# A change to a kernel

A Trainium2 kernel in raw Bass. Each change is traced through the code before it is run; then its result is given, and at the end why.

## The inputs

From the reference program:

~~~python
D_MODEL = 1024
BATCH = 1
SEQ = 256
DEPTH = 1
GRID_W = 64
CTX_LEN = 256
N_MIXERS = 2
MIXER_NA = 0
MIXER_CONV = 1
N_HEADS = 16
HEAD_DIM = D_MODEL // N_HEADS
WIN_ROWS = 8
WIN_COLS = 16
CONV_WIDTH = 31
N_EXPERTS = 32
TOP_K = 4
D_EXPERT = D_MODEL
SWIGLU_LIMIT = 7.0
SWIGLU_ALPHA = 1.702
EXPERT_BLOCK = 256
NORM_EPS = 1e-6
kernel_name = "hybrid_natten_conformer_moe_diffusion_block"
_drawn_inputs = setup_inputs
def setup_inputs(seed: int = 0) -> dict:
    key = jax.random.key(seed)
    ks = jax.random.split(key, 24)
    d, e, f = D_MODEL, N_EXPERTS, D_EXPERT
    n_na = len(range(MIXER_NA, DEPTH, N_MIXERS))
    n_conv = len(range(MIXER_CONV, DEPTH, N_MIXERS))
    nrm = lambda k, shp, s: jax.random.normal(k, shp, jnp.float32) * s
    return {
        'x': nrm(ks[0], (BATCH, SEQ, d), 1.0),
        'c': nrm(ks[1], (BATCH, d), 1.0),
        'ctx': nrm(ks[2], (BATCH, CTX_LEN, d), 1.0),
        'c_ctx': nrm(ks[3], (d,), 1.0),
        'w_ada': nrm(ks[4], (DEPTH, d, 6 * d), 0.5 * d ** -0.5),
        'b_ada': nrm(ks[5], (DEPTH, 6 * d), 0.01),
        'norm_g': 1.0 + nrm(ks[6], (DEPTH, 4, d), 0.1),
        'w_qkv': nrm(ks[7], (n_na, d, 3 * d), d ** -0.5),
        'w_o': nrm(ks[8], (n_na, d, d), d ** -0.5),
        'rpb': nrm(ks[9], (n_na, N_HEADS, 2 * WIN_ROWS - 1, 2 * WIN_COLS - 1), 0.1),
        'w_pw1': nrm(ks[10], (n_conv, d, 2 * d), d ** -0.5),
        'b_pw1': nrm(ks[11], (n_conv, 2 * d), 0.01),
        'w_dw': nrm(ks[12], (n_conv, CONV_WIDTH, d), CONV_WIDTH ** -0.5),
        'b_dw': nrm(ks[13], (n_conv, d), 0.01),
        'cn_g': 1.0 + nrm(ks[14], (n_conv, d), 0.1),
        'cn_b': nrm(ks[15], (n_conv, d), 0.01),
        'w_pw2': nrm(ks[16], (n_conv, d, d), d ** -0.5),
        'b_pw2': nrm(ks[17], (n_conv, d), 0.01),
        'w_router': nrm(ks[18], (DEPTH, d, e), d ** -0.5),
        'b_router': nrm(ks[19], (DEPTH, e), 0.01),
        'w_gu': nrm(ks[20], (DEPTH, e, d, 2 * f), d ** -0.5),
        'b_gu': nrm(ks[21], (DEPTH, e, 2 * f), 0.01),
        'w_down': nrm(ks[22], (DEPTH, e, f, d), f ** -0.5),
        'b_down': nrm(ks[23], (DEPTH, e, d), 0.01),
    }
def setup_inputs(seed=0):
    import zlib
    import numpy as np
    out = dict(_drawn_inputs(seed))
    spreads = {}
    factors = {'rpb': 3.64, 'b_router': 2.826, 'b_gu': 8.0, 'b_down': 8.0}
    for name, (base, spread) in spreads.items():
        noise = np.random.default_rng([zlib.crc32(name.encode()), seed]).standard_normal(out[name].shape)
        drawn = base * np.exp(spread * noise) if base else spread * noise
        out[name] = __import__('jax').numpy.asarray(drawn.astype(out[name].dtype))
    for name, factor in factors.items():
        out[name] = (out[name] * factor).astype(out[name].dtype)
    return out
~~~

## The kernel

This version passes the check below. Parts that the changes do not touch are left out, as marked.

~~~python
from contextlib import ExitStack
import concourse.bass as bass
from concourse import mybir
F32 = mybir.dt.float32
BF16 = mybir.dt.bfloat16
I32 = mybir.dt.int32
U32 = mybir.dt.uint32
ALU = mybir.AluOpType
ACT = mybir.ActivationFunctionType
AX = mybir.AxisListType
P = 128
D = 1024
KC = D // P
SEQ = 256
CTX = 256
TT = SEQ // P
TA = (SEQ + CTX) // P
KEYS = SEQ + CTX
HEADS = 16
HD = D // HEADS
GRID_W = 64
WIN_ROWS, WIN_COLS = 8, 16
RPB_R, RPB_C = 2 * WIN_ROWS - 1, 2 * WIN_COLS - 1
ROWS = SEQ // GRID_W
BROWS = ROWS + 2
E = 32
TOPK = 4
EPS = 1e-6
LIMIT = 7.0
ALPHA = 1.702
MASKED = -1e30
SLOTS = 32
PARTS = P // SLOTS
PW = D // PARTS
PC = PW // P
BLOCKS = E + TOPK * SEQ // SLOTS
BANK = 512
GU = 2 * D
UNIT = GU
UNITS = 12
UC = D // P
RING = 4
def build(nc, x, c_cols, ctx, w_ada, b_ada_cols, b_ada, norm_cols, norm_g, w_qkv, w_o, rpb,
          w_router, b_router, w_gu, b_gu, w_down, b_down, out):
    with ExitStack() as stack:
        def sb(name, shape, dt=F32):
            return stack.enter_context(nc.sbuf_tensor(name, shape, dt))
        def sem(name):
            return stack.enter_context(nc.semaphore(name))
        psum = stack.enter_context(nc.psum_tensor("psum", [P, 8, BANK], F32))
        warena = sb("warena", [P, 2 * 6 * UNIT])
        dn0 = KC * UNIT
        ada_slot = [warena[:, k * UNIT:(k + 1) * UNIT] for k in range(KC)]
        q_words = KC * BANK
        qkv_at = [dn0, dn0 + q_words] + [b * q_words for b in range(4)]
        qkv_blk = [warena[:, a:a + q_words].rearrange("p (k n) -> p k n", k=KC) for a in qkv_at]
        bias0 = 3 * KC * D - HEADS * BROWS * GRID_W
        bias = warena[:, bias0:].rearrange("p (h r w) -> p h r w", h=HEADS, r=BROWS)
        bada_rows = warena[:, bias0 - D:bias0]
        wo_sb = warena[:, 0:KC * D].rearrange("p (k n) -> p k n", k=KC)
        parena = sb("parena", [P, 14 * D])
        hT = parena[:, 0:4 * D].rearrange("p (k n) -> p k n", k=KC)
        xn = parena[:, 4 * D:8 * D].rearrange("p (t n) -> p t n", t=TA)
        kT = parena[:, 4 * D:8 * D].rearrange("p (k n) -> p k n", k=KC)
        v_sb = parena[:, 8 * D:12 * D].rearrange("p (t n) -> p t n", t=TA)
        qT = parena[:, 12 * D:14 * D].rearrange("p (k n) -> p k n", k=KC)
        oT = parena[:, 2 * D:4 * D].rearrange("p (k n) -> p k n", k=KC)
        acc = parena[:, 12 * D:14 * D].rearrange("p (t n) -> p t n", t=TT)
        h2T = parena[:, 2 * D:4 * D].rearrange("p (k n) -> p k n", k=KC)
        bd_sb = parena[0:E, 12 * D:13 * D]
        eq, geq = (parena[:, 13 * D + i * 256:13 * D + (i + 1) * 256]
                   .rearrange("p (t k e) -> p t k e", t=TT, k=TOPK) for i in range(2))
        x_sb = sb("x_sb", [P, TT, D])
        h2 = sb("h2", [P, TT, D])
        ctx_sb = h2
        ring2 = h2[:].rearrange("p t n -> p (t n)")
        g2_row = sb("g2_row", [P, D])
        work = sb("work", [P, 6 * D])
        g1_row, sh2_row, a2_row = (work[:, i * D:(i + 1) * D] for i in range(3))
        ada_acc = work[:, 3 * D:4 * D]
        ada_rows = work[:, 3 * D:3 * D + BANK]
        ring = [ring2[:, 0:D], ring2[:, D:2 * D], work[:, 4 * D:5 * D], work[:, 5 * D:6 * D]]
        probs = [work[:, (3 + i) * D:(4 + i) * D].rearrange("p (t n) -> p t n", t=TT) for i in range(2)]
        square = work[:, 5 * D:6 * D]
        scaled = work[:, 3 * D:5 * D].rearrange("p (t n) -> p t n", t=TT)
        probsT = [a.rearrange("p (k n) -> p k n", k=TA) for a in (work[:, 5 * D:6 * D], parena[:, 0:D])]
        xg_sb, gate_sb, up_sb, sig_sb, hid_sb, y_sb = (work[:, i * BANK:i * BANK + PW] for i in range(6))
        xgT, hidT = (work[:, i * BANK:i * BANK + PW].rearrange("p (c q s) -> p c q s", c=PC, q=PARTS)
                     for i in (6, 7))
        sel = work[:, 8 * BANK:8 * BANK + TT * SLOTS].rearrange("p (t s) -> p t s", t=TT)
        sel_gate = work[:, 9 * BANK:9 * BANK + TT * P].rearrange("p (t q s) -> p t q s", t=TT, q=PARTS)
        selT = work[:, 10 * BANK:10 * BANK + SEQ]
        bgu_raw = ring2[0:3 * E, :]
        bgu3 = sb("bgu3", [3 * E, GU], BF16)
        expert_no = sb("expert_no", [3 * E, 1])
        pick = sb("pick", [3 * E, SLOTS], BF16)
        wr_sb = sb("wr_sb", [P, KC, E])
        br_sb = sb("br_sb", [P, E])
        ident = sb("ident", [P, P])
        flip = sb("flip", [P, P])
        before = sb("before", [P, P])
        ones = sb("ones", [P, P])
        slot_no = sb("slot_no", [P, SEQ])
        c_sb = sb("c_sb", [P, KC, 2])
        csig = sb("csig", [P, KC, 2])
# ... lines 106 to 134 left out
        x_in, ctx_in, consts_in, tables_in, rows_in, bias_in, wo_in, out_done = (
            sem(n) for n in ("x_in", "ctx_in", "consts_in", "tables_in", "rows_in", "bias_in", "wo_in", "out_done"))
        ada_in = [sem(f"ada_in{k}") for k in range(KC)]
        qkv_in = [sem(f"qkv_in{b}") for b in range(6)]
        ring_in = [sem(f"ring_in{r}") for r in range(RING)]
        bada_in, bdown_in = sem("bada_in"), sem("bdown_in")
        const_ready, bias_masked = sem("const_ready"), sem("bias_masked")
        csig_ready, silu_ready = sem("csig_ready"), sem("silu_ready")
        squares, vars_ready, std_ready, rstd_ready, xn_ready = (
            sem(n) for n in ("squares", "vars_ready", "std_ready", "rstd_ready", "xn_ready"))
        ada_used, ada_ready, a1_ready = sem("ada_used"), sem("ada_ready"), sem("a1_ready")
        xT_ps, xT_dve, xT_act, hT_dve, hT_act = (
            sem(n) for n in ("xT_ps", "xT_dve", "xT_act", "hT_dve", "hT_act"))
        proj_ps, proj_sb = sem("proj_ps"), sem("proj_sb")
        ada_step, ada_sum_ps, rows_ready = sem("ada_step"), sem("ada_sum_ps"), sem("rows_ready")
        scores_ps, negmax_ready, probs_ready = sem("scores_ps"), sem("negmax_ready"), sem("probs_ready")
        probsT_ps, probsT_sb, pv_ps, rsum_ready = (
            sem(n) for n in ("probsT_ps", "probsT_sb", "pv_ps", "rsum_ready"))
        oT_ready, attn_out_ps, norm_ready = sem("oT_ready"), sem("attn_out_ps"), sem("norm_ready")
        bgu_in, bgu_step, adaT_ps, ada_rows_ps, ada_rows_sb = (
            sem(n) for n in ("bgu_in", "bgu_step", "adaT_ps", "ada_rows_ps", "ada_rows_sb"))
        res_step, x1_ready, h2_ready = sem("res_step"), sem("x1_ready"), sem("h2_ready")
        h2T_ps, h2T_dve, h2T_act, logits_ps = sem("h2T_ps"), sem("h2T_dve"), sem("h2T_act"), sem("logits_ps")
        route_step = sem("route_step")
        route, top_exp, member_ready, gates_ready, pos_ps = (
            sem(n) for n in ("route", "top_exp", "member_ready", "gates_ready", "pos_ps"))
        gatesT_ps, gatesT_sb, bdown_ps, blocks_ready = (
            sem(n) for n in ("gatesT_ps", "gatesT_sb", "bdown_ps", "blocks_ready"))
# ... lines 163 to 173 left out
        N_CONST = 12
        COUNTED = UNITS - 2
        XG_SEL, TURN, GATE_UP, YB, COMB = 0, 1, 2, 3, 4
        xg_at, selT_at = psum[:, XG_SEL, 0:PW], psum[:, XG_SEL, PW:PW + SEQ]
        turn_at, y_at = psum[:, TURN, 0:PW], psum[:, YB, 0:PW]
        def unit_at(third, u):
            third, n = (third + u // 6) % 3, u % 6
            arena = parena if third == 2 else warena
            base = 0 if third == 2 else third * 6 * UNIT
            return arena[:, base + n * UNIT:base + (n + 1) * UNIT]
        def load_unit(sp, e, third, u):
            ex = bass.ds(e, 1)
            if u < KC:
                src = w_gu[ex, u * P:(u + 1) * P, :].rearrange("o p n -> (o p) n")
                dst = unit_at(third, u)
            else:
                f = 2 * (u - KC)
                src = w_down[ex, f * P:(f + 2) * P, :].rearrange("o (c p) n -> (o p) c n", c=2)
                dst = unit_at(third, u).rearrange("p (c n) -> p c n", c=2)
            sp.dma_start(dst, src).then_inc(unit_in[u], 16)
        def wait_unit_used(sp, u, blocks):
            if u == KC - 1:
                sp.wait_ge(gu_ps, blocks)
            elif u == UNITS - 1:
                sp.wait_ge(y_ps, blocks)
            else:
                sp.wait_ge(units_used, COUNTED * blocks + (u + 1 if u < KC else u))
        @block.sync
        def _(sp):
# ... lines 203 to 205 left out
            sp.dma_start(x_sb[:], x[0].rearrange("(t p) n -> p t n", p=P)).then_inc(x_in, 16)
            sp.dma_start(ctx_sb[:], ctx[0].rearrange("(t p) n -> p t n", p=P)).then_inc(ctx_in, 16)
            for k in range(KC):
                sp.dma_start(ada_slot[k], w_ada[0, k * P:(k + 1) * P, 0:2 * D]).then_inc(ada_in[k], 16)
            wq = w_qkv[0].rearrange("(k p) n -> p k n", p=P)
            for b in range(6):
                if b >= 2:
                    sp.wait_ge(ada_used, 2 * (b - 1))
                sp.dma_start(qkv_blk[b], wq[:, :, b * BANK:(b + 1) * BANK]).then_inc(qkv_in[b], 16)
            sp.wait_ge(proj_ps, 8)
            for i in range(4):
                sp.dma_start(bada_rows[32 * i:32 * i + 1, :], b_ada[0:1, (2 + i) * D:(3 + i) * D]).then_inc(bada_in, 16)
            for a in range(2):
                for r in range(BROWS):
                    row = WIN_ROWS - 1 - 2 - a + r
                    src = bass.AP(tensor=rpb.tensor, offset=row * RPB_C + WIN_COLS - 1 - (GRID_W - 1),
                                  ap=[[1, GRID_W], [RPB_R * RPB_C, HEADS], [1, GRID_W]])
                    sp.dma_start(bias[GRID_W * a:GRID_W * (a + 1), :, r, :], src).then_inc(bias_in, 16)
            sp.dma_start(wr_sb[:], w_router[0].rearrange("(k p) e -> p k e", p=P)).then_inc(tables_in, 16)
            sp.dma_start(br_sb[:], b_router.to_broadcast([P, E])).then_inc(tables_in, 16)
            sp.wait_ge(proj_ps, 16)
            sp.dma_start(wo_sb, w_o[0].rearrange("(k p) n -> p k n", p=P)).then_inc(wo_in, 16)
            sp.wait_ge(proj_ps, 24)
            for u in range(4, KC):
                load_unit(sp, 0, 0, u)
            sp.wait_ge(rows_ready, 4)
            for part in range(3):
                sp.dma_start(bgu_raw[part * E:(part + 1) * E, :], b_gu).then_inc(bgu_in, 16)
            sp.wait_ge(scores_ps, HEADS)
            for u in range(KC, UNITS):
                load_unit(sp, 0, 0, u)
            sp.wait_ge(attn_out_ps, TT)
            sp.dma_start(bd_sb, b_down[0]).then_inc(bdown_in, 16)
            for u in range(4):
                load_unit(sp, 0, 0, u)
            for u in (0, 2, 3, 4, 5, 1):
                if u == 1:
                    sp.wait_ge(logits_ps, 1)
                sp.wait_ge(unit_in[u], 16)
                load_unit(sp, 1, 2, u)
            def load_expert(e, third, units):
                before_last = sp.value_load(first_block[0:1, bass.ds(e - 1, 1)], min_val=0, max_val=BLOCKS)
                last = sp.value_load(first_block[0:1, bass.ds(e, 1)], min_val=1, max_val=BLOCKS)
                for u in units:
                    if u < 6:
                        wait_unit_used(sp, u + 6, before_last)
                    else:
                        wait_unit_used(sp, u - 6, last)
                    sp.wait_ge(unit_in[u], landed)
                    load_unit(sp, e, third, u)
                sp.reg_add(landed, landed, 16)
# ... lines 257 to 268 left out
        def _(pool):
            made = 0
            def make(ins):
                nonlocal made
                made += 1
                ins.then_inc(const_ready, 1)
                pool.wait_ge(const_ready, made)
            make(pool.memset(ident[:], 0.0))
            make(pool.memset(flip[:], 0.0))
# ... lines 278 to 292 left out
            for i in range(4 * KC):
                cb, k = i // KC, i % KC
                if i == 0:
                    pool.wait_ge(xn_ready, TA)
                    pool.wait_ge(ada_used, KC - 1)
                if i >= RING:
                    last = i - RING
                    pool.wait_ge(ada_step, (KC + 1) * (last // KC) + last % KC + 1)
                pool.dma_start(ring[i % RING], w_ada[0, k * P:(k + 1) * P, (2 + cb) * D:(3 + cb) * D]) \
                    .then_inc(ring_in[i % RING], 16)
                if i == RING - 1:
                    for n, row in ((1, g1_row), (2, a2_row), (3, g2_row[:])):
                        pool.dma_start(row, norm_g[0, n:n + 1, :].to_broadcast([P, D])).then_inc(rows_in, 16)
            pool.wait_ge(bias_in, 16 * 2 * BROWS)
            for a in range(2):
                tab = bias[GRID_W * a:GRID_W * (a + 1)].rearrange("p h r w -> p (h r) w")
# ... lines 309 to 311 left out
                pool.affine_select(out=lo, in_=lo, compare_op=ALU.is_ge, fill=MASKED,
                                   base=WIN_COLS // 2 - (GRID_W - 1), pattern=[[0, HEADS * BROWS], [1, n]],
                                   channel_multiplier=1).then_inc(bias_masked, 1)
                pool.wait_ge(bias_masked, 2 * a + 1)
                pool.affine_select(out=hi, in_=hi, compare_op=ALU.is_ge, fill=MASKED,
                                   base=GRID_W - 1 + WIN_COLS // 2 - 1 - WIN_COLS,
                                   pattern=[[0, HEADS * BROWS], [-1, n]],
                                   channel_multiplier=-1).then_inc(bias_masked, 1)
                pool.wait_ge(bias_masked, 2 * a + 2)
            pool.wait_ge(bgu_in, 48)
            split = 0
            def part_of(ins):
                nonlocal split
                split += 1
                ins.then_inc(bgu_step, 1)
                pool.wait_ge(bgu_step, split)
            part_of(pool.tensor_copy(bgu3[:], bgu_raw))
            part_of(pool.tensor_tensor(bgu_raw, bgu_raw, bgu3[:], ALU.subtract))
            part_of(pool.tensor_copy(bgu3[E:2 * E, :], bgu_raw[E:2 * E, :]))
            third = slice(2 * E, 3 * E)
            part_of(pool.tensor_copy(bgu3[third, :], bgu_raw[third, :]))
            part_of(pool.tensor_tensor(bgu_raw[third, :], bgu_raw[third, :], bgu3[third, :], ALU.subtract))
            part_of(pool.tensor_copy(bgu3[third, :], bgu_raw[third, :]))
        @block.tensor
        def _(pe):
            pe.wait_ge(const_ready, N_CONST)
            pe.wait_ge(silu_ready, 2)
            def turn_tokens(k):
                if k == 0:
                    pe.wait_ge(xn_ready, TA)
                if k >= 4:
                    pe.wait_ge(xT_dve if k % 2 == 0 else xT_act, k // 2 - 1)
                for t in range(TA):
                    mm = pe.transpose(psum[:, k % 4, t * P:(t + 1) * P], xn[:, t, k * P:(k + 1) * P], ident[:])
                mm.then_inc(xT_ps, 1)
# ... lines 347 to 359 left out
            turn_tokens(KC - 1)
            def ada_sum(cb):
                pe.wait_ge(ada_step, (KC + 1) * (cb + 1))
                if cb >= 1:
                    pe.wait_ge(rows_ready, cb)
                for h in range(2):
                    mm = pe.matmul(psum[:, 6 + h, :], ones[:], ada_acc[:, h * BANK:(h + 1) * BANK],
                                   start=True, stop=True)
                mm.then_inc(ada_sum_ps, 1)
            for n in range(24):
                part, i = n // 8, n % 8
                blk = n // 4
                if n % 4 == 0:
                    pe.wait_ge(qkv_in[blk], 16)
                if n >= 4:
                    pe.wait_ge(proj_sb, n - 3)
                if n == 8:
                    pe.wait_ge(hT_dve, KC)
                    pe.wait_ge(hT_act, KC)
                w = qkv_blk[blk]
                for k in range(KC):
                    if n == 0:
                        pe.wait_ge(hT_dve if k % 2 == 0 else hT_act, k // 2 + 1)
                    if part < 2:
                        j = n % 4
                        width = SEQ if part == 0 else KEYS
                        mm = pe.matmul(psum[:, n % 4, 0:width], w[:, k, j * P:(j + 1) * P], hT[:, k, 0:width],
                                       start=(k == 0), stop=(k == KC - 1))
                    else:
                        t = n % 4
                        mm = pe.matmul(psum[:, n % 4, :], hT[:, k, t * P:(t + 1) * P], w[:, k, :],
                                       start=(k == 0), stop=(k == KC - 1))
                mm.then_inc(proj_ps, 1)
                if n in (13, 16, 19, 22):
                    ada_sum((13, 16, 19, 22).index(n))
            def scores(h):
                j, r = h // 2, HD * (h % 2)
                if h < 2:
                    pe.wait_ge(proj_sb, 24)
                    pe.wait_ge(bias_masked, 4)
                else:
                    pe.wait_ge(probs_ready, 2 * (h - 1))
                for t in range(TT):
                    s = psum[:, 2 * (h % 2) + t, :]
                    pe.matmul(s[:, 0:KEYS], qT[r:r + HD, j, t * P:(t + 1) * P], kT[r:r + HD, j, :],
                              start=True, stop=False)
                    mm = pe.matmul(s[:, 0:SEQ], flip[:],
                                   bias[:, h, 2 - 2 * t:2 - 2 * t + ROWS, :].rearrange("p r w -> p (r w)"),
                                   start=False, stop=True)
                mm.then_inc(scores_ps, 1)
            def turn_probs(h):
                pe.wait_ge(norm_ready, h + 1)
                if h >= 1:
                    pe.wait_ge(probsT_sb, h)
                for k in range(TA):
                    for t in range(TT):
                        o = (k % 2) * SEQ + t * P
                        mm = pe.transpose(psum[:, 4 + k // 2, o:o + P], probs[h % 2][:, t, k * P:(k + 1) * P], ident[:])
                mm.then_inc(probsT_ps, 1)
            def values(j):
                pe.wait_ge(probsT_sb, 2 * j + 2)
                if j < 2:
                    pe.wait_ge(rows_ready, 4)
                else:
                    pe.wait_ge(oT_ready, j - 1)
                for k in range(TA):
                    for o in range(2):
                        h = 2 * j + o
                        mm = pe.matmul(psum[o * HD:(o + 1) * HD, 6 + j % 2, 0:SEQ], v_sb[:, k, h * HD:(h + 1) * HD],
                                       probsT[o][:, k, :], start=(k == 0), stop=(k == TA - 1))
                mm.then_inc(pv_ps, 1)
# ... lines 431 to 446 left out
            for k in range(KC):
                if k >= 4:
                    pe.wait_ge(h2T_dve if k % 2 == 0 else h2T_act, k // 2 - 1)
                for t in range(TT):
                    mm = pe.transpose(psum[:, k % 4, t * P:(t + 1) * P], h2[:, t, k * P:(k + 1) * P], ident[:])
                mm.then_inc(h2T_ps, 1)
            pe.wait_ge(h2T_dve, KC // 2)
            pe.wait_ge(h2T_act, KC // 2)
            pe.wait_ge(tables_in, 16 * 2)
            for t in range(TT):
                for k in range(KC):
# ... lines 458 to 464 left out
            pe.matmul(psum[:, 5, 2 * E:3 * E], ones[:], member[:, 0, :], start=True, stop=False)
            pe.matmul(psum[:, 5, 2 * E:3 * E], ones[:], member[:, 1, :], start=False, stop=True).then_inc(pos_ps, 1)
            pe.wait_ge(gates_ready, TT)
            for t in range(TT):
# ... lines 469 to 476 left out
            mm.then_inc(bdown_ps, 1)
            def part_rows(q):
                return slice(q * SLOTS, (q + 1) * SLOTS)
            def combine(g, t, bank=COMB):
                if t == 0:
                    pe.wait_ge(y_ready, g + 1)
                    pe.wait_ge(selT_sb, g + 1)
                if bank == COMB:
                    pe.wait_ge(comb_taken, 2 * g + t + 2)
                for q in range(PARTS):
                    mm = pe.matmul(psum[:, bank + q, 0:PW], selT[part_rows(q), t * P:(t + 1) * P],
                                   y_sb[part_rows(q), :], start=True, stop=True)
                mm.then_inc(comb_ps, 1)
# ... lines 490 to 492 left out
            gate_up = psum[:, GATE_UP, :].rearrange("p (b n) -> p b n", b=2)
            def gate_and_up(rows, q):
                return rows.rearrange("p (b n) -> p b n", b=2)[:, :, q * PW:(q + 1) * PW]
            def expert(e, third):
# ... lines 497 to 499 left out
                with pe.Fori(g_first, g_end) as g:
# ... lines 501 to 506 left out
                    for t in range(TT):
                        for q in range(PARTS):
                            mm = pe.matmul(xg_at[part_rows(q), :], sel[:, t, :],
                                           h2[:, t, q * PW:(q + 1) * PW], start=(t == 0), stop=(t == TT - 1))
                    mm.then_inc(xg_ps, 1)
                    combine(g, 0)
                    pe.wait_ge(xg_sb_ready, g + 1)
                    for c in range(PC):
                        mm = pe.transpose(turn_at[:, c * P:(c + 1) * P], xg_sb[:, c * P:(c + 1) * P], ident[:])
                    mm.then_inc(xgT_ps, 1)
                    for q in range(PARTS):
                        pe.matmul(gate_up[part_rows(q)], pick[:], gate_and_up(bgu3[:], q), start=True, stop=False)
                    pe.wait_ge(xgT_sb, g + 1)
                    for k in range(KC):
                        pe.wait_ge(unit_in[k], 16 * e + 16)
                        for q in range(PARTS):
                            mm = pe.matmul(gate_up[part_rows(q)], xgT[:, k % PC, k // PC, :],
                                           gate_and_up(unit[k], q), start=False, stop=(k == KC - 1))
                        mm.then_inc(units_used if k < KC - 1 else gu_ps, 1)
                    combine(g, 1)
                    pe.wait_ge(swiglu, 4 * g + 4)
# ... lines 528 to 551 left out
        def _(act):
            act.wait_ge(consts_in, 48)
            act.activation(csig[:], c_sb[:], ACT.Sigmoid).then_inc(csig_ready, 1)
            for t in range(TA):
# ... lines 556 to 562 left out
                act.activation(square, src, ACT.Square, accum_out=ss[:, t:t + 1]).then_inc(squares, 1)
            def deviation(n, lo, hi):
                act.wait_ge(vars_ready, n)
                act.activation(std[:, lo:hi], var[:, lo:hi], ACT.Sqrt).then_inc(std_ready, 1)
            deviation(1, 0, TA)
            for k in range(1, KC, 2):
                act.wait_ge(xT_ps, k + 1)
                act.copy(hT[:, k, :], psum[:, k % 4, :]).then_inc(xT_act, 1)
            act.wait_ge(xT_act, KC // 2)
            act.wait_ge(a1_ready, 2)
            for v in range(2):
                for k in range(1, KC, 2):
                    half = hT[:, k, v * SEQ:(v + 1) * SEQ]
                    act.activation(half, half, ACT.Identity, bias=ada[:, k, v:v + 1],
                                   scale=a1[:, k, v:v + 1]).then_inc(hT_act, 1)
            for n in range(24):
                part, i = n // 8, n % 8
                act.wait_ge(proj_ps, n + 1)
                if part == 0:
                    ins = act.activation(qT[:, i, :], psum[:, n % 4, 0:SEQ], ACT.Copy, scale=HD ** -0.5)
                elif part == 1:
                    ins = act.copy(kT[:, i, :], psum[:, n % 4, :])
                else:
                    ins = act.copy(v_sb[:, i % 4, (i // 4) * BANK:(i // 4 + 1) * BANK], psum[:, n % 4, :])
                ins.then_inc(proj_sb, 1)
            def take_heads(j):
                act.wait_ge(pv_ps, j + 1)
                act.copy(oT[:, j, :], psum[:, 6 + j % 2, 0:SEQ]).then_inc(oT_ready, 1)
            for h in range(HEADS):
                act.wait_ge(negmax_ready, h + 1)
                if h < 2:
                    act.wait_ge(rows_ready, 4)
                else:
                    act.wait_ge(probsT_ps, h - 1)
                for t in range(TT):
                    act.activation(probs[h % 2][:, t, :], psum[:, 2 * (h % 2) + t, :], ACT.Exp,
                                   bias=negmax[:, h, t:t + 1],
                                   accum_out=psumexp[:, h, t:t + 1]).then_inc(probs_ready, 1)
                if h >= 3 and h % 2 == 1:
# ... lines 602 to 614 left out
            for k in range(1, KC, 2):
                act.wait_ge(h2T_ps, k + 1)
                act.copy(h2T[:, k, :], psum[:, k % 4, 0:SEQ]).then_inc(h2T_act, 1)
            act.wait_ge(route, 1)
            for t in range(TT):
# ... lines 620 to 627 left out
            with act.Fori(0, E) as e:
                g_first = act.value_load(first_block[0:1, bass.ds(e, 1)], min_val=0, max_val=BLOCKS)
                g_end = act.value_load(first_block[0:1, bass.ds(e + 1, 1)], min_val=1, max_val=BLOCKS)
                with act.Fori(g_first, g_end) as g:
                    act.wait_ge(xg_ps, g + 1)
                    act.copy(xg_sb, xg_at).then_inc(xg_sb_ready, 1)
                    act.wait_ge(xgT_ps, g + 1)
                    act.copy(xgT, turned).then_inc(xgT_sb, 1)
                    act.wait_ge(swiglu, 4 * g + 1)
                    act.activation(sig_sb, gate_sb, ACT.Sigmoid, scale=ALPHA).then_inc(sig_ready, 1)
                    act.wait_ge(hidT_ps, g + 1)
                    act.copy(hidT, turned).then_inc(hidT_sb, 1)
                    act.wait_ge(y_ps, g + 1)
                    act.copy(y_sb, y_at).then_inc(y_ready, 1)
            for t in range(TT):
                act.wait_ge(fin_step, t + 1)
# ... lines 644 to 647 left out
        def _(dve):
            def inverse_deviation(n, n_squares, lo, hi):
                dve.wait_ge(squares, n_squares)
                dve.tensor_scalar(var[:, lo:hi], ss[:, lo:hi], 1.0 / D, EPS, ALU.mult, ALU.add).then_inc(vars_ready, 1)
                dve.wait_ge(std_ready, n)
                dve.reciprocal(rstd[:, lo:hi], std[:, lo:hi]).then_inc(rstd_ready, 1)
                dve.wait_ge(rstd_ready, n)
            dve.memset(silu[:], 0.0).then_inc(silu_ready, 1)
# ... lines 656 to 662 left out
            def take_tokens(k):
                dve.wait_ge(xT_ps, k + 1)
                dve.tensor_copy(hT[:, k, :], psum[:, k % 4, :]).then_inc(xT_dve, 1)
            for k in range(0, KC - 2, 2):
                take_tokens(k)
# ... lines 668 to 676 left out
            dve.scalar_tensor_tensor(out=a1[:], in0=ada[:, KC:2 * KC, :], scalar=1.0,
                                     in1=ng0[:].unsqueeze(2).to_broadcast([P, KC, 2]),
                                     op0=ALU.add, op1=ALU.mult).then_inc(a1_ready, 1)
            dve.wait_ge(a1_ready, 2)
            dve.wait_ge(xT_dve, KC // 2)
            for v in range(2):
                for k in range(0, KC, 2):
                    half = hT[:, k, v * SEQ:(v + 1) * SEQ]
                    dve.tensor_scalar(half, half, a1[:, k, v:v + 1], ada[:, k, v:v + 1],
                                      ALU.mult, ALU.add).then_inc(hT_dve, 1)
            step = 0
            for cb in range(4):
                for k in range(KC):
                    i = cb * KC + k
                    dve.wait_ge(ring_in[i % RING], 16 * (i // RING + 1))
                    if k == 0:
                        if cb >= 1:
                            dve.wait_ge(ada_sum_ps, cb)
                        ins = dve.tensor_scalar(ada_acc, ring[i % RING], silu[:, k, 0:1], None, ALU.mult)
                    else:
                        dve.wait_ge(ada_step, step)
                        ins = dve.scalar_tensor_tensor(out=ada_acc, in0=ring[i % RING], scalar=silu[:, k, 0:1],
                                                       in1=ada_acc, op0=ALU.mult, op1=ALU.add)
                    ins.then_inc(ada_step, 1)
                    step += 1
                if cb == 0:
                    dve.wait_ge(bada_in, 64)
                dve.wait_ge(ada_step, step)
                one = ada_acc[32 * cb:32 * cb + 1, :]
                dve.tensor_tensor(one, one, bada_rows[32 * cb:32 * cb + 1, :], ALU.add).then_inc(ada_step, 1)
                step += 1
                dve.wait_ge(ada_sum_ps, cb + 1)
                total = psum[:, 6:8, :].rearrange("p b n -> p (b n)")
                if cb == 0:
                    dve.wait_ge(rows_in, 48)
                    ins = dve.tensor_tensor(g1_row, total, g1_row, ALU.mult)
                elif cb == 1:
                    ins = dve.tensor_copy(sh2_row, total)
                elif cb == 2:
# ... lines 716 to 720 left out
            for i in range(HEADS + 1):
# ... lines 722 to 730 left out
                if i < HEADS:
                    h = i
                    dve.wait_ge(scores_ps, h + 1)
                    dve.tensor_reduce(negmax[:, h, :], psum[:, 2 * (h % 2):2 * (h % 2) + 2, :], AX.X, ALU.max,
                                      negate=True).then_inc(negmax_ready, 1)
                if i >= 1:
                    h = i - 1
# ... lines 738 to 757 left out
            for k in range(0, KC, 2):
                dve.wait_ge(h2T_ps, k + 1)
                dve.tensor_copy(h2T[:, k, :], psum[:, k % 4, 0:SEQ]).then_inc(h2T_dve, 1)
            steps = [1]
            def routed(ins):
                steps[0] += 1
                ins.then_inc(route_step, 1)
                dve.wait_ge(route_step, steps[0] - 1)
            dve.wait_ge(logits_ps, 1)
            dve.wait_ge(tables_in, 32)
            routed(dve.tensor_tensor(logits, psum[:, 4, 0:TT * E].rearrange("p (t e) -> p t e", t=TT),
                                     br_sb[:].unsqueeze(1).to_broadcast([P, TT, E]), ALU.add))
# ... lines 770 to 803 left out
            dve.wait_ge(gatesT_ps, 1)
            dve.tensor_copy(gatesT, psum[0:E, 6, 0:SEQ]).then_inc(gatesT_sb, 1)
            dve.memset(y_sb, 0.0).then_inc(y_ready, 1)
            dve.memset(selT, 0.0).then_inc(selT_sb, 1)
# ... lines 808 to 812 left out
            def add_rows(g, t, bank=COMB):
                a = acc[:, t, :].rearrange("p (q n) -> p q n", q=PARTS)
                dve.wait_ge(comb_ps, 2 * g + t + 1)
                dve.wait_ge(comb_taken, 2 * g + t + 1)
                dve.tensor_tensor(a, psum[:, bank:bank + PARTS, 0:PW], a, ALU.add) \
                    .then_inc(comb_taken, 1)
# ... lines 819 to 855 left out
def kernel(**inputs):
# ... lines 857 to 859 left out
    a = {n: np.asarray(v) for n, v in inputs.items()}
    def cols(v):
        return np.ascontiguousarray(np.moveaxis(v.reshape(v.shape[:-1] + (-1, P)), -1, 0))
    host = {
# ... lines 864 to 883 left out
    for name, v in host.items():
        arrays[f"in_{name}"] = np.ascontiguousarray(v)
        args.append(nc.dram_tensor(f"in_{name}", v.shape, F32, kind="ExternalInput").ap())
    out = nc.dram_tensor("out_0", (1, SEQ, D), F32, kind="ExternalOutput").ap()
# ... lines 888 to 891 left out
~~~

## The check

Each version is built for the chip and then run in the instruction-level simulator with its race detector on. The run must end, and the outputs must be finite and agree with the reference within bounds. A version can fail by a data race, a semaphore race, a deadlock, NaN or inf, wrong values, a read of memory that it has not written, or a refusal by the build. The simulator fills memory that was never written with NaN and refuses most reads of bytes that still belong to an earlier tile.

## Change 1, to the kernel above

~~~diff
--- before.py
+++ after.py
@@ -2,6 +2,7 @@
 import concourse.bass as bass
 from concourse import mybir
 F32 = mybir.dt.float32
+F32R = mybir.dt.float32r
 BF16 = mybir.dt.bfloat16
 I32 = mybir.dt.int32
 U32 = mybir.dt.uint32
@@ -40,6 +41,7 @@
 UNITS = 12
 UC = D // P
 RING = 4
+STEPS = 4 * KC // 2
 def build(nc, x, c_cols, ctx, w_ada, b_ada_cols, b_ada, norm_cols, norm_g, w_qkv, w_o, rpb,
           w_router, b_router, w_gu, b_gu, w_down, b_down, out):
     with ExitStack() as stack:
@@ -48,16 +50,20 @@
         def sem(name):
             return stack.enter_context(nc.semaphore(name))
         psum = stack.enter_context(nc.psum_tensor("psum", [P, 8, BANK], F32))
+        with ExitStack() as first:
+            w_lo_r, hT_hi_r, v_hi_r, hT_lo_r, _, k_hi_r = (
+                first.enter_context(nc.sbuf_tensor(name, [P, words], F32R)) for name, words in
+                (("w_lo_r", 16 * D), ("hT_hi_r", 4 * D), ("v_hi_r", 4 * D),
+                 ("hT_lo_r", 4 * D), ("between_r", 4 * D), ("k_hi_r", 4 * D)))
         warena = sb("warena", [P, 2 * 6 * UNIT])
         dn0 = KC * UNIT
         ada_slot = [warena[:, k * UNIT:(k + 1) * UNIT] for k in range(KC)]
         q_words = KC * BANK
         qkv_at = [dn0, dn0 + q_words] + [b * q_words for b in range(4)]
         qkv_blk = [warena[:, a:a + q_words].rearrange("p (k n) -> p k n", k=KC) for a in qkv_at]
-        bias0 = 3 * KC * D - HEADS * BROWS * GRID_W
-        bias = warena[:, bias0:].rearrange("p (h r w) -> p h r w", h=HEADS, r=BROWS)
-        bada_rows = warena[:, bias0 - D:bias0]
-        wo_sb = warena[:, 0:KC * D].rearrange("p (k n) -> p k n", k=KC)
+        bias = warena[:, 0:HEADS * BROWS * GRID_W].rearrange("p (h r w) -> p h r w", h=HEADS, r=BROWS)
+        wo_sb = warena[:, KC * D:2 * KC * D].rearrange("p (k n) -> p k n", k=KC)
+        hT_hi = warena[:, 16 * D:20 * D].rearrange("p (k n) -> p k n", k=KC)
         parena = sb("parena", [P, 14 * D])
         hT = parena[:, 0:4 * D].rearrange("p (k n) -> p k n", k=KC)
         xn = parena[:, 4 * D:8 * D].rearrange("p (t n) -> p t n", t=TA)
@@ -70,6 +76,13 @@
         bd_sb = parena[0:E, 12 * D:13 * D]
         eq, geq = (parena[:, 13 * D + i * 256:13 * D + (i + 1) * 256]
                    .rearrange("p (t k e) -> p t k e", t=TT, k=TOPK) for i in range(2))
+        hT_hi_r, hT_lo_r = (a[:].rearrange("p (k n) -> p k n", k=KC) for a in (hT_hi_r, hT_lo_r))
+        def w_hi(s, k_place=parena[:, 8 * D:12 * D], v_place=warena[:, 20 * D:24 * D]):
+            a = k_place if s < STEPS // 2 else v_place
+            return a[:, (s % 4) * D:(s % 4 + 1) * D].rearrange("p (k n) -> p k n", k=2)
+        def w_raw(s, place=warena):
+            a = qkv_at[2 + s // 4] + 2 * (s % 4) * BANK
+            return place[:, a:a + 2 * BANK].rearrange("p (k n) -> p k n", k=2)
         x_sb = sb("x_sb", [P, TT, D])
         h2 = sb("h2", [P, TT, D])
         ctx_sb = h2
@@ -91,7 +104,9 @@
         sel_gate = work[:, 9 * BANK:9 * BANK + TT * P].rearrange("p (t q s) -> p t q s", t=TT, q=PARTS)
         selT = work[:, 10 * BANK:10 * BANK + SEQ]
         bgu_raw = ring2[0:3 * E, :]
-        bgu3 = sb("bgu3", [3 * E, GU], BF16)
+        bgu3_all = sb("bgu3", [P, GU], BF16)
+        bgu3 = bgu3_all[0:3 * E, :]
+        bada_rows = bgu3_all[:].bitcast(F32)
         expert_no = sb("expert_no", [3 * E, 1])
         pick = sb("pick", [3 * E, SLOTS], BF16)
         wr_sb = sb("wr_sb", [P, KC, E])
@@ -146,6 +161,8 @@
         xT_ps, xT_dve, xT_act, hT_dve, hT_act = (
             sem(n) for n in ("xT_ps", "xT_dve", "xT_act", "hT_dve", "hT_act"))
         proj_ps, proj_sb = sem("proj_ps"), sem("proj_sb")
+        hT_hi_ready, hT_lo_ready, w_hi_ready, w_lo_ready, w_used = (
+            sem(n) for n in ("hT_hi_ready", "hT_lo_ready", "w_hi_ready", "w_lo_ready", "w_used"))
         ada_step, ada_sum_ps, rows_ready = sem("ada_step"), sem("ada_sum_ps"), sem("rows_ready")
         scores_ps, negmax_ready, probs_ready = sem("scores_ps"), sem("negmax_ready"), sem("probs_ready")
         probsT_ps, probsT_sb, pv_ps, rsum_ready = (
@@ -212,31 +229,31 @@
                 if b >= 2:
                     sp.wait_ge(ada_used, 2 * (b - 1))
                 sp.dma_start(qkv_blk[b], wq[:, :, b * BANK:(b + 1) * BANK]).then_inc(qkv_in[b], 16)
-            sp.wait_ge(proj_ps, 8)
             for i in range(4):
                 sp.dma_start(bada_rows[32 * i:32 * i + 1, :], b_ada[0:1, (2 + i) * D:(3 + i) * D]).then_inc(bada_in, 16)
+            sp.dma_start(wr_sb[:], w_router[0].rearrange("(k p) e -> p k e", p=P)).then_inc(tables_in, 16)
+            sp.dma_start(br_sb[:], b_router.to_broadcast([P, E])).then_inc(tables_in, 16)
+            sp.wait_ge(proj_ps, 16)
             for a in range(2):
                 for r in range(BROWS):
                     row = WIN_ROWS - 1 - 2 - a + r
                     src = bass.AP(tensor=rpb.tensor, offset=row * RPB_C + WIN_COLS - 1 - (GRID_W - 1),
                                   ap=[[1, GRID_W], [RPB_R * RPB_C, HEADS], [1, GRID_W]])
                     sp.dma_start(bias[GRID_W * a:GRID_W * (a + 1), :, r, :], src).then_inc(bias_in, 16)
-            sp.dma_start(wr_sb[:], w_router[0].rearrange("(k p) e -> p k e", p=P)).then_inc(tables_in, 16)
-            sp.dma_start(br_sb[:], b_router.to_broadcast([P, E])).then_inc(tables_in, 16)
-            sp.wait_ge(proj_ps, 16)
+            load_unit(sp, 0, 0, 3)
+            sp.wait_ge(proj_ps, 24)
             sp.dma_start(wo_sb, w_o[0].rearrange("(k p) n -> p k n", p=P)).then_inc(wo_in, 16)
-            sp.wait_ge(proj_ps, 24)
-            for u in range(4, KC):
+            for u in range(KC, UNITS):
                 load_unit(sp, 0, 0, u)
             sp.wait_ge(rows_ready, 4)
             for part in range(3):
                 sp.dma_start(bgu_raw[part * E:(part + 1) * E, :], b_gu).then_inc(bgu_in, 16)
             sp.wait_ge(scores_ps, HEADS)
-            for u in range(KC, UNITS):
+            for u in range(3):
                 load_unit(sp, 0, 0, u)
             sp.wait_ge(attn_out_ps, TT)
             sp.dma_start(bd_sb, b_down[0]).then_inc(bdown_in, 16)
-            for u in range(4):
+            for u in range(4, KC):
                 load_unit(sp, 0, 0, u)
             for u in (0, 2, 3, 4, 5, 1):
                 if u == 1:
@@ -325,8 +342,8 @@
                 split += 1
                 ins.then_inc(bgu_step, 1)
                 pool.wait_ge(bgu_step, split)
-            part_of(pool.tensor_copy(bgu3[:], bgu_raw))
-            part_of(pool.tensor_tensor(bgu_raw, bgu_raw, bgu3[:], ALU.subtract))
+            part_of(pool.tensor_copy(bgu3, bgu_raw))
+            part_of(pool.tensor_tensor(bgu_raw, bgu_raw, bgu3, ALU.subtract))
             part_of(pool.tensor_copy(bgu3[E:2 * E, :], bgu_raw[E:2 * E, :]))
             third = slice(2 * E, 3 * E)
             part_of(pool.tensor_copy(bgu3[third, :], bgu_raw[third, :]))
@@ -366,32 +383,47 @@
                     mm = pe.matmul(psum[:, 6 + h, :], ones[:], ada_acc[:, h * BANK:(h + 1) * BANK],
                                    start=True, stop=True)
                 mm.then_inc(ada_sum_ps, 1)
-            for n in range(24):
-                part, i = n // 8, n % 8
-                blk = n // 4
-                if n % 4 == 0:
+            for n in range(8):
+                blk, j = n // 4, n % 4
+                if j == 0:
                     pe.wait_ge(qkv_in[blk], 16)
                 if n >= 4:
                     pe.wait_ge(proj_sb, n - 3)
-                if n == 8:
-                    pe.wait_ge(hT_dve, KC)
-                    pe.wait_ge(hT_act, KC)
-                w = qkv_blk[blk]
                 for k in range(KC):
                     if n == 0:
                         pe.wait_ge(hT_dve if k % 2 == 0 else hT_act, k // 2 + 1)
-                    if part < 2:
-                        j = n % 4
-                        width = SEQ if part == 0 else KEYS
-                        mm = pe.matmul(psum[:, n % 4, 0:width], w[:, k, j * P:(j + 1) * P], hT[:, k, 0:width],
-                                       start=(k == 0), stop=(k == KC - 1))
-                    else:
-                        t = n % 4
-                        mm = pe.matmul(psum[:, n % 4, :], hT[:, k, t * P:(t + 1) * P], w[:, k, :],
-                                       start=(k == 0), stop=(k == KC - 1))
+                    mm = pe.matmul(psum[:, j, 0:SEQ], qkv_blk[blk][:, k, j * P:(j + 1) * P], hT[:, k, 0:SEQ],
+                                   start=(k == 0), stop=(k == KC - 1))
                 mm.then_inc(proj_ps, 1)
-                if n in (13, 16, 19, 22):
-                    ada_sum((13, 16, 19, 22).index(n))
+            ada_sum(0)
+            for s in range(STEPS):
+                blk = s // 4
+                pe.wait_ge(w_hi_ready, s + 1)
+                pe.wait_ge(w_lo_ready, s + 1)
+                hi, lo = w_hi(s, k_hi_r, v_hi_r), w_raw(s, w_lo_r)
+                for c in range(2):
+                    k = 2 * (s % 4) + c
+                    if blk == 0:
+                        pe.wait_ge(hT_hi_ready, k + 1)
+                        pe.wait_ge(hT_lo_ready, k + 1)
+                    x_hi, x_lo = hT_hi_r[:, k, :], hT_lo_r[:, k, :]
+                    for j in range(4):
+                        if k == 0:
+                            pe.wait_ge(proj_sb, 8 + 4 * blk + j - 3)
+                        cols = slice(j * P, (j + 1) * P)
+                        for i, (w, xx) in enumerate(((hi, x_hi), (hi, x_lo), (lo, x_hi))):
+                            if blk < 2:
+                                lhsT, rhs = w[:, c, cols], xx
+                            else:
+                                lhsT, rhs = xx[:, cols], w[:, c, :]
+                            mm = pe.matmul(psum[:, j, :], lhsT, rhs, start=(k == 0 and i == 0),
+                                           stop=(k == KC - 1 and i == 2))
+                        if k == KC - 1:
+                            mm.then_inc(proj_ps, 1)
+                        elif j == 3 and c == 1:
+                            mm.then_inc(w_used, 1)
+                if s in (5, 9, 13):
+                    ada_sum((s - 1) // 4)
             def scores(h):
                 j, r = h // 2, HD * (h % 2)
                 if h < 2:
@@ -515,7 +547,7 @@
                         mm = pe.transpose(turn_at[:, c * P:(c + 1) * P], xg_sb[:, c * P:(c + 1) * P], ident[:])
                     mm.then_inc(xgT_ps, 1)
                     for q in range(PARTS):
-                        pe.matmul(gate_up[part_rows(q)], pick[:], gate_and_up(bgu3[:], q), start=True, stop=False)
+                        pe.matmul(gate_up[part_rows(q)], pick[:], gate_and_up(bgu3, q), start=True, stop=False)
                     pe.wait_ge(xgT_sb, g + 1)
                     for k in range(KC):
                         pe.wait_ge(unit_in[k], 16 * e + 16)
@@ -575,7 +607,7 @@
                     half = hT[:, k, v * SEQ:(v + 1) * SEQ]
                     act.activation(half, half, ACT.Identity, bias=ada[:, k, v:v + 1],
                                    scale=a1[:, k, v:v + 1]).then_inc(hT_act, 1)
-            for n in range(24):
+            def take_group(n):
                 part, i = n // 8, n % 8
                 act.wait_ge(proj_ps, n + 1)
                 if part == 0:
@@ -585,6 +617,34 @@
                 else:
                     ins = act.copy(v_sb[:, i % 4, (i // 4) * BANK:(i // 4 + 1) * BANK], psum[:, n % 4, :])
                 ins.then_inc(proj_sb, 1)
+            def split_high(s):
+                if s % 4 == 0:
+                    act.wait_ge(qkv_in[2 + s // 4], 16)
+                if s in range(4, STEPS // 2) or s >= 3 * STEPS // 4:
+                    last = s - 4
+                    if last % 4 == 3:
+                        act.wait_ge(proj_ps, 8 + last + 1)
+                    else:
+                        act.wait_ge(w_used, 3 * (last // 4) + last % 4 + 1)
+                act.copy(w_hi(s, k_hi_r, v_hi_r), w_raw(s)).then_inc(w_hi_ready, 1)
+            for n in range(8):
+                take_group(n)
+                if n == 3:
+                    act.wait_ge(hT_dve, 2 * KC // 2)
+                    act.wait_ge(hT_act, 2 * KC // 2)
+                    for k in range(KC):
+                        act.copy(hT_hi_r[:, k, :], hT[:, k, :]).then_inc(hT_hi_ready, 1)
+                if n == 6:
+                    for s in range(4):
+                        split_high(s)
+            for blk in range(4):
+                for i in range(3):
+                    if blk < 3:
+                        split_high(4 * (blk + 1) + i)
+                for j in range(4):
+                    take_group(8 + 4 * blk + j)
+                if blk < 3:
+                    split_high(4 * (blk + 1) + 3)
             def take_heads(j):
                 act.wait_ge(pv_ps, j + 1)
                 act.copy(oT[:, j, :], psum[:, 6 + j % 2, 0:SEQ]).then_inc(oT_ready, 1)
@@ -684,9 +744,20 @@
                     half = hT[:, k, v * SEQ:(v + 1) * SEQ]
                     dve.tensor_scalar(half, half, a1[:, k, v:v + 1], ada[:, k, v:v + 1],
                                       ALU.mult, ALU.add).then_inc(hT_dve, 1)
+            def split_low(s):
+                dve.wait_ge(w_hi_ready, s + 1)
+                dve.tensor_tensor(w_raw(s, w_lo_r), w_raw(s), w_hi(s), ALU.subtract).then_inc(w_lo_ready, 1)
             step = 0
             for cb in range(4):
+                if cb == 1:
+                    dve.wait_ge(proj_ps, 8)
+                    for k in range(KC):
+                        dve.wait_ge(hT_hi_ready, k + 1)
+                        dve.tensor_tensor(hT_lo_r[:, k, :], hT[:, k, :], hT_hi[:, k, :],
+                                          ALU.subtract).then_inc(hT_lo_ready, 1)
                 for k in range(KC):
+                    if cb > 0 and k % 2 == 0:
+                        split_low(4 * cb + k // 2)
                     i = cb * KC + k
                     dve.wait_ge(ring_in[i % RING], 16 * (i // RING + 1))
                     if k == 0:
@@ -700,6 +771,8 @@
                     ins.then_inc(ada_step, 1)
                     step += 1
                 if cb == 0:
+                    for s in range(4):
+                        split_low(s)
                     dve.wait_ge(bada_in, 64)
                 dve.wait_ge(ada_step, step)
                 one = ada_acc[32 * cb:32 * cb + 1, :]
~~~

### Trace

1. Hunks in order.
- `F32R` alias; `STEPS = 16`.
- Six F32R tensors in a nested stack, closed before `warena`: 16D, 4D, 4D, 4D, 4D, 4D words.
- `bias` moves to `warena[0:6D]`, `wo_sb` to 8D:16D; `hT_hi` is 16D:20D; `w_hi` and `w_raw` are helpers.
- `bgu3` becomes 96 rows of a 128-row BF16 tensor, whose F32 view is `bada_rows`.
- Five new semaphores.
- SP: bada, wr and br loads earlier; bias and unit 3 after `proj_ps` 16; `wo` and units 8 to 11 after 24; units 0 to 2 after the scores; units 4 to 7 after `attn_out_ps`.
- Pool and PE: `bgu3[:]` becomes `bgu3`.
- PE: q groups in F32; k and v as 16 steps of three F32R products; `ada_sum` placed anew.
- ACT: `take_group`, `split_high`, hT high parts.
- DVE: hT low parts, `split_low`.

2. Do the F32R names cover the intended bytes? They are the first SBUF tensors: `w_lo_r` 0:16D, `hT_hi_r` 16D:20D, `v_hi_r` 20D:24D, then `hT_lo_r`, `between_r` and `k_hi_r` over 24D:36D. With the stack closed, `warena` takes 24D (2*6*2048 words) and `parena` the following 14D. So `hT_lo_r` is `parena` 0:4D (hT) and `k_hi_r` is `parena` 8D:12D. The F32 views `hT_hi`, `k_place` and `v_place` name exactly those ranges, provided that freed space is handed out again from the same start, which the added `between_r` filler presumes. No space grows: a 96-row tensor already reserves its bytes on all partitions.

3. Is `bada_rows` right? 2048 BF16 are 4096 bytes, or 1024 F32 = D. DMAs write rows 0, 32, 64, 96; DVE reads `bada_rows[32 * cb:32 * cb + 1, :]` after `bada_in` 64, the full four DMAs. Pool first writes `bgu3` after `bgu_in` 48, whose DMAs follow SP's `wait_ge(rows_ready, 4)`, and DVE's fourth row comes after its cb = 3 addition. Ordered.

4. Splitting hT. ACT, after `take_group(3)` (`proj_ps` 4), waits `hT_dve` 8 and `hT_act` 8, the totals of 2 x 4 each, then writes `hT_hi_r` over q block 0 at 16D. Groups 0 to 3 were its only readers, so the block is dead. DVE overwrites hT in place with the low part after `proj_ps` 8, when all q matmuls that read hT are complete, and after `hT_hi_ready` k + 1, when ACT has read that slice. Each F32 read of `hT_hi` follows its write. Closed.

5. Splitting weights, s = 0: `w_raw(0)` is `warena` 0:1024, filled under `qkv_in[2]`, awaited by ACT. ACT writes `w_hi(0)` at `parena` 8D; DVE waits `w_hi_ready` 1 and subtracts in place; PE waits both counters. Middle, s = 6: raw at 4D + 2048, slot 2. Last, s = 15: raw at 12D + 3072, slot 3 of `v_place`. Each is [128, 2, 512], so k = 2*(s%4) + c matches the block layout.

6. Is a high slot overwritten early? `w_used` rises for s%4 = 0, 1, 2, three per block. s = 4 waits 1 (s = 0 done). s = 7 has last = 3 and waits `proj_ps` 12, the whole of block 0. s = 8 to 11 go to 20D:24D, q block 1, dead since `proj_ps` 8, which `take_group(7)` awaited. s = 12 waits 7 = 6 + 1; s = 15 waits `proj_ps` 20. DVE's read of the slot precedes `w_lo_ready`, which PE awaited before counting. No overlap.

7. `k_hi_r` shares bytes with `v_sb`. Its last reader is PE at s = 7, ending at `proj_ps` 16; the first `v_sb` write, `take_group(16)`, waits 17. `kT` at 4D:8D lies over `xn`, dead after the turns. Closed.

8. PE groups: block b, column group j goes to bank j, and n = 8 + 4b + j. `start` is only at k = 0, i = 0, `stop` at k = 7, i = 2. Four groups stay open at once, one per bank; the Trainium skill's PSUM page says `first_mm` clears only the bank of its own output, so none destroys another. `ada_sum` uses banks 6 and 7. At k = 0 the wait is `proj_sb` 8 + 4b + j - 3: for b = 0, j = 0 it is 5, the copy of group 4 from bank 0; for b = 3, j = 3 it is 20, group 19. Operands: k uses [128,128] weights against 512 tokens; v uses 128 tokens against 512 columns, both within one bank. Both matmul operands are F32R and were written as F32R by ACT or DVE. hi*hi + hi*lo + lo*hi omits only lo*lo, a second-order term, so values should stay near full precision.

9. Can the three engines lock? `ada_sum(0)` needs `ada_step` 9. DVE first does `split_low(0..3)`, needing `split_high(0..3)`, which ACT issues after `take_group(6)`; PE's groups 0 to 7 need nothing later (group 7 waits `proj_sb` 4). Then DVE gets `ada_sum_ps` 1 and makes hT low parts, and PE runs s = 0. ACT's `split_high(4)` waits s = 0, `split_high(5)` s = 1, `split_high(6)` s = 2, all with low parts already made.

10. `ada_sum(1)` at s = 5 needs `ada_step` 18, hence `split_low(7)`, hence `split_high(7)`, after `take_group(8..11)` and `proj_ps` 12, reached at s = 3. s = 4 and 5 need only lows 4 and 5. `ada_sum(2)` at s = 9 needs `split_high(11)`, behind `take_group(15)`, satisfied at s = 7. `ada_sum(3)` at s = 13 needs `split_high(15)`, `proj_ps` 20, satisfied at s = 11. The `rows_ready` waits 1, 2, 3 follow DVE's taking of each earlier sum. Pool's ring waits count `ada_step`, still 9 per cb; the splits do not increment it. No cycle.

11. SP reuse. Bias (16*6*64 = 6144 words, 6D) and unit 3 (6D:8D) replace k blocks at 0:8D after `proj_ps` 16, when s = 7 is complete and so are the in-place DVE writes PE awaited. `wo_sb` at 8D:16D and units 8 to 11 at 16D:24D follow `proj_ps` 24. Units 0 to 2 (0:6D) follow the last bias reader, `scores_ps` 16; units 4 to 7 (8D:16D) follow `attn_out_ps`, the last `wo_sb` reader. All twelve are loaded once, so `unit_in` still reaches 16 each. Bias still has twelve DMAs, matching `16 * 2 * BROWS`.

12. Does the earlier SP order starve anyone? `bada_in` follows the q/k/v loads, which wait on `ada_used` up to 8, and not on PE's sums. Bias comes after `proj_ps` 16, and Pool asks for it only after its ring. The full wait 32 on `tables_in` is unchanged. Each new semaphore has one incrementing engine.

13. Weighing: no fault found. The riskiest access is DVE's and PE's use of the recycled high slots through two names; the `act.wait_ge(w_used, ...)` and `proj_ps` pair in `split_high` closes it. The residual doubt is the builder's handling of tensors used after their stack closed, and of the F32 `bitcast`. The forecast is a pass.

Verdict before the run: it passes the check (chance of passing: 82 in 100).

### Result

The version read memory that it had not written, or went out of bounds.

~~~text
RuntimeError: Attempt to read data for sbuf tensor parena (id: 13) accessed memory that's potentially conflicting with
  - k_hi_r (line 55, 
~~~

## Trying a fix

The message, cut after `k_hi_r (line 55,`, refuses a read through `parena` of bytes that belong to `k_hi_r`. ACT writes them with `act.copy(w_hi(s, k_hi_r, v_hi_r), w_raw(s))`. After `w_hi_ready`, DVE's `split_low(0)` reads them with `w_hi(s)`, whose default `k_place=parena[:, 8 * D:12 * D]` names another tensor. The addresses agree and the wait is present; the last writer's name does not match. That default set the fault off. `v_place=warena[:, 20 * D:24 * D]` and `hT_hi = warena[:, 16 * D:20 * D]` repeat the slip against `v_hi_r` and `hT_hi_r`. The repair must read through the writing tensor, still as F32. Changing the views serves this: PE needs the F32R names that ACT writes, and a write through the F32 views would remove the F32R rounding.

~~~diff
--- before.py
+++ after.py
@@ -64,5 +64,5 @@
         bias = warena[:, 0:HEADS * BROWS * GRID_W].rearrange("p (h r w) -> p h r w", h=HEADS, r=BROWS)
         wo_sb = warena[:, KC * D:2 * KC * D].rearrange("p (k n) -> p k n", k=KC)
-        hT_hi = warena[:, 16 * D:20 * D].rearrange("p (k n) -> p k n", k=KC)
+        hT_hi = hT_hi_r[:].bitcast(F32).rearrange("p (k n) -> p k n", k=KC)
         parena = sb("parena", [P, 14 * D])
         hT = parena[:, 0:4 * D].rearrange("p (k n) -> p k n", k=KC)
@@ -78,5 +78,5 @@
                    .rearrange("p (t k e) -> p t k e", t=TT, k=TOPK) for i in range(2))
         hT_hi_r, hT_lo_r = (a[:].rearrange("p (k n) -> p k n", k=KC) for a in (hT_hi_r, hT_lo_r))
-        def w_hi(s, k_place=parena[:, 8 * D:12 * D], v_place=warena[:, 20 * D:24 * D]):
+        def w_hi(s, k_place=k_hi_r[:].bitcast(F32), v_place=v_hi_r[:].bitcast(F32)):
             a = k_place if s < STEPS // 2 else v_place
             return a[:, (s % 4) * D:(s % 4 + 1) * D].rearrange("p (k n) -> p k n", k=2)
~~~

DVE now reads all three high parts through the tensors ACT wrote, at the same addresses and as F32. The low parts are already written and read by PE under their own F32R names, and later uses through `warena` and `parena` are written there first. No count or space changes. The risk is that `bitcast` from F32R is refused, that ownership outlives an overwrite under another name, or that a hidden later fault appears. Chance of passing: 77 in 100.

The patched version passed the check.

The run confirms that reading the three high parts through the names ACT wrote satisfies the check, and that `bitcast` from F32R builds. It tested both lines together, so neither alone is proven, and it was not on a chip. The patch only quiets the check: addresses, dtypes and waits are unchanged, and nothing is given up. The tries name `split_low(0)` as the refused read; the message names no instruction, so that rests on code order.

## Why change 1 failed

The rule that decides the case is the check's own: most reads are refused if the bytes still belong to another tensor's data. It goes by the name under which the bytes were last written, beside their address.

Before the change no printed SBUF tensor lay over `warena` or `parena`. Their many views, such as `hT`, `kT` and `v_sb`, are slices of one tensor, so a write and the read that follows it carry the same name.

`w_hi_ready` already puts the write before the read, at the same addresses by the declared sizes. The code thus shows only the checker objecting; a chip was not run.

The trace in hindsight. Step 2 went wrong. It held that "The F32 views `hT_hi`, `k_place` and `v_place` name exactly those ranges" and took matching addresses for enough, without asking under which name the bytes had been written. Step 4 ("Each F32 read of `hT_hi` follows its write. Closed.") and step 5 repeated the slip.

Step 13 wrongly reported "no fault found". It named the slots used "through two names" as riskiest and closed them with `w_used` and `proj_ps`, which order accesses but do not change whose data the bytes hold.

The printed check already says that most reads of bytes belonging to an earlier tile are refused. Comparing `act.copy(w_hi(s, k_hi_r, v_hi_r), ...)` with DVE's plain `w_hi(s)` would have shown it. The patched version keeps the offsets and waits of steps 2 to 6 and passes, so the names alone decided the result.

To carry over. When a change lays separately named SBUF tensors over the same bytes, check for each read that it uses the tensor name under which those bytes were last written; equal addresses and a semaphore between them do not satisfy this checker.
